# A change to a kernel

A Trainium2 kernel in Tile. Each change is traced through the code before it is run; then its result is given, and at the end why.

## The inputs

From the reference program:

~~~python
D_MODEL = 1024
BATCH = 1
SEQ = 256
DEPTH = 2
DEC_BATCH = 8
DEC_SEQ = 8
PAST_LEN = 2048
PAGE_SIZE = 128
GLA_HEADS = 4
GLA_DK = D_MODEL // 8
GLA_DV = D_MODEL // 4
GLA_GATE_RANK = 16
GLA_GATE_NORM = 16.0
GLA_CHUNK = 64
RWKV_HEAD = 64
RWKV_HEADS = D_MODEL // RWKV_HEAD
RWKV_WIDTH = RWKV_HEADS * RWKV_HEAD
RWKV_DECAY_LORA = 64
RWKV_A_LORA = 64
RWKV_G_LORA = 128
RWKV_GN_EPS = 64e-5
LRU_WIDTH = D_MODEL
LRU_BLOCKS = 8
LRU_BLOCK = LRU_WIDTH // LRU_BLOCKS
LRU_C = 8.0
CONV_W = 4
SSD_INNER = D_MODEL
SSD_HEADDIM = 64
SSD_HEADS = SSD_INNER // SSD_HEADDIM
SSD_GROUPS = 2
SSD_STATE = 128
SSD_CHUNK = 64
SSD_CONV_CH = SSD_INNER + 2 * SSD_GROUPS * SSD_STATE
D_FF = -(-8 * D_MODEL // (3 * 256)) * 256
NORM_EPS = 1e-6
GLA_COLS = 2 * GLA_HEADS * GLA_DK + 2 * GLA_HEADS * GLA_DV + GLA_GATE_RANK
RWKV_COLS = 3 * RWKV_WIDTH + RWKV_DECAY_LORA + RWKV_A_LORA + RWKV_G_LORA
IN0 = GLA_COLS + RWKV_COLS
MIX0 = GLA_HEADS * GLA_DV + RWKV_WIDTH
~~~

The reference program's inputs, by name, type and shape:

~~~text
x_prompt: float32 [1, 256, 1024]
x_sample: float32 [8, 8, 1024]
state_gla: float32 [8, 4, 128, 256]
state_rwkv: float32 [8, 16, 64, 64]
state_rwkv_shift: float32 [8, 3328]
state_lru: float32 [8, 1024]
state_lru_conv: float32 [8, 3, 1024]
state_ssd: float32 [8, 16, 64, 128]
state_ssd_conv: float32 [8, 3, 1536]
w_in0: float32 [1024, 6416]
gla_w_a2: float32 [16, 512]
gla_b_a: float32 [512]
gla_g_norm: float32 [256]
rwkv_mu: float32 [3328]
rwkv_w0: float32 [1024]
rwkv_w2: float32 [64, 1024]
rwkv_a0: float32 [1024]
rwkv_a2: float32 [64, 1024]
rwkv_g2: float32 [128, 1024]
rwkv_k_k: float32 [1024]
rwkv_k_a: float32 [1024]
rwkv_r_k: float32 [16, 64]
rwkv_ln_w: float32 [1024]
rwkv_ln_b: float32 [1024]
w_out0: float32 [2048, 1024]
w_in1: float32 [1024, 4624]
lru_conv_w: float32 [4, 1024]
lru_conv_b: float32 [1024]
lru_w_r: float32 [8, 128, 128]
lru_b_r: float32 [8, 128]
lru_w_i: float32 [8, 128, 128]
lru_b_i: float32 [8, 128]
lru_lambda: float32 [1024]
ssd_conv_w: float32 [4, 1536]
ssd_conv_b: float32 [1536]
ssd_dt_bias: float32 [16]
ssd_a_log: float32 [16]
ssd_d: float32 [16]
ssd_norm_w: float32 [1024]
w_out1: float32 [2048, 1024]
g_mix: float32 [2, 1024]
g_ffn: float32 [2, 1024]
w_ffn_gate: float32 [2, 1024, 2816]
w_ffn_up: float32 [2, 1024, 2816]
w_ffn_down: float32 [2, 2816, 1024]
g_final: float32 [1024]
~~~

## The kernel

This version passes the check below. Parts that the changes do not touch are left out, as marked.

~~~python
import math
from contextlib import ExitStack
import concourse.bass as bass
import concourse.tile as tile
from concourse import mybir
from concourse._compat import with_exitstack
from concourse.masks import make_identity
F32 = mybir.dt.float32
F32R = mybir.dt.float32r
I32 = mybir.dt.int32
AF = mybir.ActivationFunctionType
OP = mybir.AluOpType
AX = mybir.AxisListType
PSUM = bass.MemoryType.PSUM
P = 128
D = 1024
KD = 8
NP_ = 256
NS = 64
NT = 320
NB = 8
DFF = 2816
KF = DFF // P
R0 = 3088
GAMMA = math.exp(-0.5)
LNEXP = "natural_log_exp_and_others"
class Net:
    def __init__(self, ctx, tc, A, O):
        self.ctx, self.tc, self.nc, self.A, self.O = ctx, tc, tc.nc, A, O
        self.n = 0
        self.cst = ctx.enter_context(tc.tile_pool(name="cst", bufs=1))
        self.wp = ctx.enter_context(tc.tile_pool(name="wp", bufs=1))
        self.xp = ctx.enter_context(tc.tile_pool(name="xp", bufs=1))
        self.sp = ctx.enter_context(tc.tile_pool(name="sp", bufs=1))
        self.ps = ctx.enter_context(tc.tile_pool(name="ps", bufs=1, space=PSUM))
        self.dr = ctx.enter_context(tc.tile_pool(name="dr", bufs=1, space=bass.MemoryType.DRAM))
        self.NSP = 8
        self.dq = self.nc.sync
# ... lines 39 to 42 left out
    def t(self, pool, shape, tag, bufs=1, dt=F32):
        return pool.tile(list(shape), dt, name=self.nm(tag), tag=tag, bufs=bufs)
    def acc(self):
        return self.t(self.ps, [P, 512], "acc", self.NACC)
    def mx(self):
        return self.t(self.ps, [P, 512], "mx", self.NMX)
# ... lines 49 to 57 left out
    def act(self, out, in_, f, scale=1.0, bias=None):
        if bias is None:
            self.nc.scalar.activation(out, in_, f, scale=scale)
        else:
            self.nc.scalar.activation(out, in_, f, scale=scale, bias=bias)
    def tt(self, out, a, b, op, eng=None):
        (eng or self.nc.vector).tensor_tensor(out, a, b, op=op)
    def stt(self, out, a, s, b, op0, op1):
        self.nc.vector.scalar_tensor_tensor(out, a, s, b, op0=op0, op1=op1)
    def mm(self, out, l, r, start=True, stop=True):
        self.nc.tensor.matmul(out, l, r, start=start, stop=stop)
    def tr(self, out, in_):
        k = in_.shape[0]
        self.nc.tensor.transpose(out, in_, self.ident[:k, :k])
# ... lines 72 to 74 left out
    def consts(self):
        nc, c = self.nc, self.cst
        self.ident = self.t(c, [P, P], "ident")
        make_identity(nc, self.ident)
        self.one = self.t(c, [P, 1], "one")
        nc.gpsimd.memset(self.one, 1.0)
        self.ones = self.t(c, [P, P], "ones")
        nc.gpsimd.memset(self.ones, 1.0)
        self.eps = {}
        for v in (1e-6, 1e-5, 64e-5):
# ... lines 85 to 90 stand in the diff
        raw = self.t(pool, [rows, P], tag + "r")
        at, r = {}, 0
        for name, ap, n in specs:
            self.dq.dma_start(out=raw[r:r + n, :], in_=ap)
            at[name] = (r, n)
            r += n
        ps = self.mx()
        self.tr(ps[:, :rows], raw[:rows, :])
        col = self.t(pool, [P, rows], tag + "c")
        nc.vector.tensor_copy(col, ps[:, :rows])
        return {k: col[:, a:a + n] for k, (a, n) in at.items()}
    def split(self, src):
        s = self.t(self.sp, [P, 2, NT], "sp", self.NSP, F32R)
        self.act(s[:, 0, :], src, AF.Copy)
        self.tt(s[:, 1, :], src, s[:, 0, :].bitcast(F32), OP.subtract)
        return s
    def wload(self, w, r0, nk, c0, nc_):
        raw = self.t(self.wp, [P, 8, P], "wraw", 3)
        hi = self.t(self.wp, [P, 8, P], "whi", 2, F32R)
        lo = self.t(self.wp, [P, 8, P], "wlo", 2, F32R)
# ... lines 111 to 115 left out
    def lin(self, acc, w, r0, xs, c0, nc_=P, start=True, stop=True):
        n = len(xs)
        for k0 in range(0, n, 8):
            nk = min(8, n - k0)
            hi, lo = self.wload(w, r0 + k0 * P, nk, c0, nc_)
            for k in range(nk):
                x = xs[k0 + k]
                a = start and k0 + k == 0
                z = stop and k0 + k == n - 1
                o = acc[:nc_, :NT]
                self.mm(o, hi[:, k, :nc_], x[:, 0, :], a, False)
                self.mm(o, hi[:, k, :nc_], x[:, 1, :], False, False)
                self.mm(o, lo[:, k, :nc_], x[:, 0, :], False, z)
    def rstd(self, sq, n, eps, out):
        ps = self.mx()
        for i, s in enumerate(sq):
# ... lines 132 to 187 stand in the diff
                hid.append(z)
            for m in range(KD):
                ad = self.acc()
                self.lin(ad, wd, 0, hid, m * P)
                self.tt(self.x[:, m, :], self.x[:, m, :], ad[:, :NT], OP.add)
    def out_proj(self, w, chunks, xd=None):
        for i in range(0, len(chunks), 8):
            xs = [self.split(c) for _, c in chunks[i:i + 8]]
# ... lines 196 to 203 left out
    def final(self, g):
        nc, O = self.nc, self.O
        with self.tc.tile_pool(name="fin", bufs=1) as p:
            ssum = self.t(p, [P, NT], "nsum", 1)
            for c in range(KD):
                if c == 0:
                    self.act(ssum, self.x[:, c, :], AF.Square)
                else:
                    sq = self.t(p, [P, NT], "nsq", 2)
# ... lines 213 to 234 left out
    def masks0(self, pool):
# ... lines 236 to 251 left out
        bo = self.t(pool, [P, P], "bones")
        nc.gpsimd.memset(bo, 0.0)
        for b in (0, 64):
# ... lines 255 to 261 stand in the diff
                x = e[r:r + 32]
                self.sel(x, [[1, 32], [-1, 8]], -16 * (r // 64) - 8 * d, 0, 1.0, OP.not_equal)
                self.sel(x, [[0, 32], [0, 8]], -16 if d else 15, 1 if d else -1)
        self.tt(self.eye, self.eye, e1, OP.add, nc.gpsimd)
        self.rst = self.t(pool, [P, NT], "rst")
        nc.gpsimd.memset(self.rst, 1.0)
        nc.gpsimd.memset(self.rst[:, 0:NP_:64], 0.0)
# ... lines 269 to 285 stand in the diff
                sp.append((n, A['rwkv_' + n].rearrange("(n p) -> n p", p=P), 8))
# ... lines 287 to 293 stand in the diff
            self.omu = self.t(p, [P, 26], "omu")
            nc.vector.tensor_scalar(self.omu, p0['mu'], -1.0, 1.0, op0=OP.mult, op1=OP.add)
            self.hw0, self.ha0, self.hka, self.oka = (self.t(p, [P, 8], n) for n in ("hw0", "ha0", "hka", "oka"))
# ... lines 297 to 325 stand in the diff
            self.lora, self.sgl = lora, sg
            mix, gla = [], []
            parts = getattr(self, 'parts', 'rwkv gla out')
            G = self.gla_front(h, W)
            q = self.rwkv_front(0, h, W)
            for i in range(4):
                mix += self.rwkv_back(q)
                if i < 3:
                    q = self.rwkv_front(i + 1, h, W)
                gla += self.gla_head(i, G, h, W)
            self.shift_out()
            if hasattr(self, 'dbg'):
                for i, t in enumerate(gla):
                    nc.sync.dma_start(out=self.dbg[i * P:(i + 1) * P, :], in_=t)
                for i, t in enumerate(mix):
                    nc.sync.dma_start(out=self.dbg[1024 + i * P:1024 + (i + 1) * P, :], in_=t)
# ... lines 342 to 362 stand in the diff
        return self.t(self.m0, [P, 512], "b2", 5)
    def rwkv_front(self, quarter, h, W):
        q = type("Quarter", (), {})()
        q.n = quarter
        t = lambda tag, w, n=1: self.t(self.m0, [P, 2, w], tag, n)
        q.AR = t("AR", 640).rearrange("p m (c a t) -> p m c a t", c=5, a=2)
        q.BKt = t("BKt", 640).rearrange("p m (c k) -> p m c k", c=5)
        q.SV = t("SV", 640).rearrange("p m (c k) -> p m c k", c=5)
        q.G = t("G", 640).rearrange("p m (c h t) -> p m c h t", c=5, h=2)
        q.GA = self.t(self.m0, [P, 64, 32], "GA", 1)
        q.GS = self.t(self.m0, [P, 2, 2, 64], "GS", 1)
# ... lines 374 to 387 stand in the diff
            self.nc.vector.tensor_scalar(kn[:, i, :], z[:, :NT], 1e-24, None, op0=OP.max)
        self.act(kn, kn, AF.Ln)
        self.act(kn, kn, AF.Exp, -0.5)
        for i in range(2):
            self.rwkv_pair(q, quarter * 2 + i, i, h, W, kr[i], kn[:, i, :])
# ... lines 393 to 397 left out
        return self.rwkv_norm(q)
    def rwkv_pair(self, q, m, i, h, W, kr, kn):
# ... lines 400 to 426 stand in the diff
        IW, Wp = cu, sg
        nc.vector.tensor_copy(q.wc[:, i, 0:4], Wt[:, 63:NP_:64])
# ... lines 429 to 445 stand in the diff
        self.stt(r, r, col('r_k'), kr, OP.mult, OP.mult)
        z = self.mx()
        self.mm(z[:, :NT], self.bones, r)
        self.tt(q.bv[:, i, :], z[:, :NT], v, OP.mult)
        for lo, n in ((0, 4), (4, 1)):
            z = self.mx()
            for c in range(lo, lo + n):
                self.tr(z[:, (c - lo) * P:(c - lo + 1) * P], BK[:, c, :, :].rearrange("p a t -> p (a t)"))
# ... lines 454 to 458 left out
        for lo, n in ((0, 4), (4, 1)):
# ... lines 460 to 494 left out
    def rwkv_inverse_s(self, q):
# ... lines 496 to 499 left out
        us, U, X, xr, T = (t[:64, 0:32], t[:32, 64:128], t[:32, 128:192], t[:, 192:208], t[:32, 256:320])
        nc.vector.tensor_reduce(us.rearrange("p (g t) -> p g t", t=8),
                                q.GS[0:64].rearrange("p m h (b t) -> p (m h) t b", t=8), axis=AX.X, op=OP.add)
        self.dq.dma_start(out=usd.rearrange("m h s t -> s (m h) t"), in_=us.rearrange("p (g t) -> p g t", t=8))
        self.dq.dma_start(out=U, in_=usd.rearrange("m h (b s) t -> (m h b) (s t)", s=8))
        v = lambda x: x.rearrange("p (s t) -> p s t", t=8)
        self.solve(v(U), v(X), T, 8)
        self.dq.dma_start(out=xsd.rearrange("m h (b s) t -> (m h b) (s t)", s=8), in_=X)
# ... lines 508 to 515 left out
    def rwkv_inverse(self, q):
        nc = self.nc
        U = self.t(self.m0, [P, 32, 32], "U", 1)
        X = self.t(self.m0, [P, 32, 8], "X", 1)
        T = self.t(self.m0, [P, 256], "T", 1)
# ... lines 521 to 532 left out
        XT = U.rearrange("p t s -> p (t s)")[:, :256].rearrange("p (t g) -> p t g", g=32)
        nc.vector.transpose(XT, X.rearrange("p s t -> p t s"))
        q.Tt = Tt = self.t(self.m0, [P, 2, 4, 64], "Tt", 1)
        for a in range(2):
            for b in range(2):
                src = XT[a * 64 + b * 32:a * 64 + b * 32 + 32].rearrange("p t (b g h) -> p h g b t", b=2, h=2)
# ... lines 539 to 582 left out
    def rwkv_prompt(self, q):
        nc = self.nc
        S = None
        for c in range(4):
# ... lines 587 to 606 left out
            if c:
                tmp = self.t(self.m0, [P, 2, 64], "rw", 2)
# ... lines 609 to 618 left out
        self.dq.dma_start(out=self.O[3][0, q.n * 4:q.n * 4 + 4].rearrange("h v k -> v h k"),
                            in_=o.rearrange("v (h k) -> v h k", k=64))
    def rwkv_sample(self, q):
        nc, A, O = self.nc, self.A, self.O
# ... lines 623 to 682 left out
    def rwkv_norm(self, q):
        nc, p0 = self.nc, self.p0
        yc, sq = (self.t(self.m0, [P, 2, NT], "fn", 2) for _ in range(2))
# ... lines 686 to 697 left out
        for i in range(2):
# ... lines 699 to 703 left out
            wg = self.t(self.m0, [P, P], "wg", 1)
# ... lines 705 to 726 left out
    def stack(self, src, first):
        t = self.g1_(F32R)
        v = t[:, :256].rearrange("p (b a t) -> p b a t", b=NB, a=4)
        hi, lo = (v[:, :, 0::2], v[:, :, 1::2]) if first else (v[:, :, 0:2], v[:, :, 2:4])
# ... lines 731 to 733 left out
        for a in range(2):
            self.tt(lo[:, :, a], s, hi[:, :, 0].bitcast(F32), OP.subtract)
        return t
    def g1_(self, dt=F32):
        return self.t(self.m0, [P, NT], "gg", self.NG1, dt)
    def gla_front(self, h, W):
        nc, A, O, p0 = self.nc, self.A, self.O, self.p0
        self.masks_gla(self.l0)
        hgn = self.t(self.l0, [P, 2], "hgn")
# ... lines 743 to 751 stand in the diff
            z = self.mx()
            ba = p0['b_a'][:, i:i + 1]
            self.mm(z[:, :NT], a2[:, i * P:(i + 1) * P], al)
# ... lines 755 to 762 left out
    def gla_head(self, i, G, h, W):
        nc, A, O = self.nc, self.A, self.O
        b, hgn = G
        b = b[:, i]
        E1, E2, E3 = self.g1_(), self.g1_(), self.g1_()
        self.act(E1, b, AF.Exp, 1.0 / 16)
        self.act(E2, b, AF.Exp, -1.0 / 16)
        for lo, hi, n, l in ((0, NP_, 4, 64), (NP_, NT, NB, 8)):
            x = b[:, lo:hi].rearrange("p (c t) -> p c t", t=l)
            self.tt(E3[:, lo:hi].rearrange("p (c t) -> p c t", t=l), x[:, :, l - 1:l].to_broadcast([P, n, l]), x,
# ... lines 773 to 785 stand in the diff
        self.mm(z[:64, NP_:NT], kd[:, NP_:NT], qd[:, NP_:NT])
        PT = self.PT[i % 2]
        nc.vector.copy_predicated(PT[:, :NP_], self.mkg[:, :NP_], z[:, :NP_])
# ... lines 789 to 798 stand in the diff
        kt = self.t(self.m0, [P, 256], "gkt", 1).rearrange("p (g k) -> p g k", g=2)
        z = self.mx()
        y = self.mx()
        for j in range(2):
            for g in range(2):
                self.tr(z[:, g * 256 + j * P:g * 256 + j * P + P], v[j][:, g * P:(g + 1) * P])
            self.tr(y[:64, j * P:(j + 1) * P], v[j][:, NP_:NT])
        self.act(vt, z.rearrange("p (g v) -> p g v", g=2), AF.Copy)
# ... lines 807 to 834 left out
        self.dq.dma_start(out=O[2][0, i], in_=S[4])
# ... lines 836 to 846 left out
        for b4 in range(4):
            S0 = self.t(self.m0, [P, 2, 256], "S0", 3)
            self.dq.dma_start(out=S0, in_=sd[b4, i])
            for g in range(2):
                c0 = NP_ + (g * 4 + b4) * 8
# ... lines 852 to 862 left out
        for j in range(2):
            self.act(o[j], Z[j][:, :NT], AF.Copy)
        sq = [self.g1_(), self.g1_()]
        for j in range(2):
            self.act(sq[j], o[j], AF.Square)
        self.tt(sq[0], sq[0], sq[1], OP.add, nc.gpsimd)
        r = sq[1]
        self.rstd([sq[0]], 256, 1e-5, r)
        res = []
# ... lines 872 to 882 stand in the diff
    def softplus(self, pool, out, u):
        nc = self.nc
        r, n = u.shape
# ... lines 886 to 925 left out
    def g1(self, dt=F32):
        return self.t(self.m1, [P, NT], "g1", self.NG1, dt)
    NG1, NS4 = 14, 13
    def s4(self):
        return self.t(self.m1, [P, 1024], "s4", self.NS4)
    def conv(self, acc, ch, n, w, b, pad, out):
        nc = self.nc
# ... lines 933 to 977 stand in the diff
            self.masks1(p)
            self.hbr, self.hbi, self.hnw = (self.t(p, [P, 8], n) for n in ("hbr", "hbi", "hnw"))
            for dst, n in ((self.hbr, 'br'), (self.hbi, 'bi'), (self.hnw, 'nw')):
                nc.vector.tensor_scalar(dst, p1[n], 0.5, None, op0=OP.mult)
            nl, pl = self.t(p, [P, 8], "nl"), self.t(p, [P, 8], "pl")
            with tc.tile_pool(name="spl", bufs=1) as q:
                nc.vector.tensor_scalar(nl, p1['lam'], -1.0, None, op0=OP.mult)
# ... lines 985 to 988 left out
            v16 = self.t(p, [16, 2], "v16")
            for i, n in enumerate(('ssd_dt_bias', 'ssd_a_log')):
                self.dq.dma_start(out=v16[:, i:i + 1], in_=A[n].rearrange("(h a) -> h a", a=1))
            self.act(v16[:, 1:2], v16[:, 1:2], AF.Exp)
            nc.vector.tensor_scalar(v16[:, 1:2], v16[:, 1:2], -1.0, None, op0=OP.mult)
            self.v16 = v16
            self.dcol = self.t(p, [P, 8], "dcol")
            for hh in range(2):
                self.dq.dma_start(out=self.dcol[hh * 64:hh * 64 + 64],
                                    in_=A['ssd_d'].rearrange("(m a) -> a m", a=2)[hh].partition_broadcast(64))
# ... lines 999 to 1015 stand in the diff
                s = self.ssd_front(h, W)
            if 'lru' in parts:
                lru = [self.lru_front(n, h, W) for n in range(8)]
                self.lru_out()
            if 'ssd' in parts:
                ssd = self.ssd_back(s, h, W)
# ... lines 1022 to 1024 left out
            if hasattr(self, 'dbg'):
                for i, t in enumerate(lru):
                    nc.sync.dma_start(out=self.dbg[i * P:(i + 1) * P, :], in_=t)
                for i, t in enumerate(ssd):
                    nc.sync.dma_start(out=self.dbg[1024 + i * P:1024 + (i + 1) * P, :], in_=t)
            if 'out' in parts:
                self.out_proj(A['w_out1'], [(0, c) for c in lru] + [(1024, c) for c in ssd])
# ... lines 1032 to 1039 stand in the diff
        for nm_, b in (('lru_w_r', self.hbr), ('lru_w_i', self.hbi)):
            w = self.t(self.m1, [P, P], "lrw", 2)
            self.dq.dma_start(out=w, in_=A[nm_][n])
            z = self.mx()
            self.mm(z[:, :NT], w, xc)
            t = self.g1()
            self.act(t, z[:, :NT], AF.Tanh, 0.5, col(b))
            th.append(t)
        r, i = th
        av, e = self.g1(), self.g1()
        self.act(av, r, AF.Exp, col(self.nl), col(self.nl))
        self.act(r, r, AF.Tanh, col(self.pl), col(self.pl))
        self.act(e, av, AF.Square)
        self.stt(e, e, 1.0, r, OP.add, OP.mult)
        self.act(e, e, AF.Sqrt)
# ... lines 1055 to 1061 stand in the diff
        nc.vector.tensor_tensor_scan(hs, av, i, 0.0, op0=OP.mult, op1=OP.add)
# ... lines 1063 to 1071 stand in the diff
        self.act(s, s, AF.Tanh, 0.044715 * math.sqrt(2.0 / math.pi))
# ... lines 1073 to 1086 stand in the diff
        pl = self.m1
# ... lines 1088 to 1096 stand in the diff
        nc.vector.tensor_tensor_scan(cs, self.rs16, u, 0.0, op0=OP.mult, op1=OP.add)
        nc.vector.tensor_copy(R[32:48], cs)
        cl = u
        for lo, hi, n, l in ((0, NP_, 4, 64), (NP_, NT, NB, 8)):
            x = cs[:, lo:hi].rearrange("p (c t) -> p c t", t=l)
            self.tt(cl[:, lo:hi].rearrange("p (c t) -> p c t", t=l), x[:, :, l - 1:l].to_broadcast([16, n, l]), x,
                    OP.subtract)
# ... lines 1104 to 1110 left out
        self.dq.dma_start(out=csd.rearrange("c h t -> h c t"), in_=cs.rearrange("h (c t) -> h c t", t=64))
        self.dq.dma_start(out=ecd, in_=ec)
        self.dq.dma_start(out=dwd, in_=dw)
# ... lines 1114 to 1119 left out
        self.dq.dma_start(out=q.Ls.rearrange("p h t -> p (h t)"),
                            in_=csd[4].rearrange("h t -> (h t)").partition_broadcast(64))
# ... lines 1122 to 1127 left out
        ps = self.mx()
# ... lines 1129 to 1133 left out
        ps = self.mx()
# ... lines 1135 to 1137 left out
        self.act(dec, ps[:, :64].rearrange("p (c h) -> p c h", c=4), AF.Exp)
        for x, tk, r in ((q.L[0], TK[:, 0, 32:48], P), (q.L[1], TK[:, 1, 32:48], P), (q.Ls, TK[:64, 2, 32:48], 64)):
            self.tt(x, x, tk.unsqueeze(2).to_broadcast([r, 16, 64]), OP.subtract)
# ... lines 1141 to 1148 stand in the diff
            self.act(t, y, AF.Tanh, 0.5)
            o = self.t(pool, [P, NT], tag, bufs)
            self.stt(t, t, 1.0, y, OP.add, OP.mult)
            self.act(o, t, AF.Copy, 0.5)
# ... lines 1153 to 1222 left out
        for hf in range(2):
# ... lines 1224 to 1228 left out
        self.dq.dma_start(out=O[7][0].rearrange("(m a) e s -> (a e) m s", a=2), in_=o)
        return q
    def stack1(self, s, first):
        t = self.g1(F32R)
        v = t[:, :256].rearrange("p (b a t) -> p b a t", b=NB, a=4)
        hi, lo = (v[:, :, 0::2], v[:, :, 1::2]) if first else (v[:, :, 0:2], v[:, :, 2:4])
# ... lines 1235 to 1240 left out
    def ssd_back(self, q, h, W):
        out = []
        for gr in range(2):
            ys, ss = [], None
            for m in range(gr * 4, gr * 4 + 4):
                y = self.ssd_pair(q, m, h, W)
                ys.append(y)
                sq = self.g1()
# ... lines 1249 to 1259 left out
    def ssd_pair(self, q, m, h, W):
        nc, A, O = self.nc, self.A, self.O
        gr = m // 4
        N = self.s4().rearrange("p (b s) -> p b s", b=NB)
        self.dq.dma_start(out=N, in_=A['state_ssd'][:, 2 * m:2 * m + 2].rearrange("b a e s -> (a e) b s"))
        T = self.s4().rearrange("p (b s) -> p b s", b=NB)
        for hf in range(2):
# ... lines 1267 to 1270 left out
        I = self.mx()
# ... lines 1272 to 1274 left out
        for b in range(NB):
            c0 = NP_ + b * 8
# ... lines 1277 to 1300 left out
        st = self.g1(F32R)
        self.act(st[:, :256], z[:, :256], AF.Copy)
        for g in range(2):
            z = self.mx()
            self.mm(z, st[:, g * P:(g + 1) * P], q.Bx[gr][:, g].rearrange("p b s -> p (b s)"))
            for b4 in range(4):
                b = g * 4 + b4
# ... lines 1308 to 1328 stand in the diff
    n.ffn(1, g['f1'])
    n.final(g['fin'])
_INS = ['x_prompt', 'x_sample', 'state_gla', 'state_rwkv', 'state_rwkv_shift', 'state_lru', 'state_lru_conv',
        'state_ssd', 'state_ssd_conv', 'w_in0', 'gla_w_a2', 'gla_b_a', 'gla_g_norm', 'rwkv_mu', 'rwkv_w0',
        'rwkv_w2', 'rwkv_a0', 'rwkv_a2', 'rwkv_g2', 'rwkv_k_k', 'rwkv_k_a', 'rwkv_r_k', 'rwkv_ln_w', 'rwkv_ln_b',
        'w_out0', 'w_in1', 'lru_conv_w', 'lru_conv_b', 'lru_w_r', 'lru_b_r', 'lru_w_i', 'lru_b_i', 'lru_lambda',
        'ssd_conv_w', 'ssd_conv_b', 'ssd_dt_bias', 'ssd_a_log', 'ssd_d', 'ssd_norm_w', 'w_out1', 'g_mix', 'g_ffn',
# ... lines 1336 to 1339 left out
def kernel(**inputs):
# ... lines 1341 to 1344 left out
    arrays, A, O = {}, {}, []
    for name in _INS:
        a = _np.ascontiguousarray(inputs[name])
        arrays[f"in_{name}_dram"] = a
        A[name] = nc.dram_tensor(f"in_{name}_dram", a.shape, mybir.dt.from_np(a.dtype), kind="ExternalInput").ap()
    for i, shape in enumerate(_OUTS):
        O.append(nc.dram_tensor(f"out_{i}_dram", shape, F32, kind="ExternalOutput").ap())
# ... lines 1352 to 1355 left out
~~~

## The check

Each version is built for the chip and then run in the instruction-level simulator with its race detector on. The run must end, and the outputs must be finite and agree with the reference within bounds. A version can fail by a data race, a semaphore race, a deadlock, NaN or inf, wrong values, a read of memory that it has not written, or a refusal by the build. The simulator fills memory that was never written with NaN and refuses most reads of bytes that still belong to an earlier tile. Tile gives a tile its slot at its first write; tiles of one tag take their slots in the order in which the code first writes them, while other ready work may be reordered; a deadlock over slots is found when the kernel is built.

## Change 1, to the kernel above

~~~diff
--- before.py
+++ after.py
@@ -85,6 +85,27 @@
             e = self.t(c, [P, 1], f"eps{len(self.eps)}")
             nc.gpsimd.memset(e, v)
             self.eps[v] = e
+    def rows_in(self, out, rows):
+        ps = self.mx()
+        n = rows.shape[0]
+        for r0 in range(0, n, P):
+            k = min(P, n - r0)
+            s = self.t(self.cst, [P, P], "rows", 3)
+            self.dq.dma_start(out=s[:k], in_=rows[r0:r0 + k])
+            self.tr(ps[:, r0:r0 + k], s[:k])
+        self.nc.vector.tensor_copy(out, ps[:, :n])
+    def rows_out(self, cols, *dst):
+        n = cols.shape[1]
+        for r0 in range(0, n, P):
+            k = min(P, n - r0)
+            ps = self.mx()
+            self.tr(ps[:k, :P], cols[:, r0:r0 + k])
+            s = self.t(self.cst, [P, P], "rows", 3)
+            self.nc.vector.tensor_copy(s[:k], ps[:k, :P])
+            for c0, rows in dst:
+                lo, hi = max(r0, c0), min(r0 + k, c0 + rows.shape[0])
+                if lo < hi:
+                    self.dq.dma_start(out=rows[lo - c0:hi - c0], in_=s[lo - r0:hi - r0])
     def params(self, pool, tag, specs):
         nc = self.nc
         rows = sum(s[2] for s in specs)
@@ -132,56 +153,75 @@
             self.mm(ps[:, :NT], self.ones, s, i == 0, i == len(sq) - 1)
         self.act(out, ps[:, :NT], AF.Ln, 1.0 / n, self.eps[eps])
         self.act(out, out, AF.Exp, -0.5)
-    def norm(self, pool, x, g):
+    def norm(self, tmp, x, g, room, first):
         nc = self.nc
-        ssum = self.t(pool, [P, NT], "nsum", 1)
+        h = type("Normed", (), {})()
+        h.raw, h.first, h.tmp = [], first, tmp
+        ssum = tmp()
         for c in range(KD):
+            s = room()
+            self.act(s[:, 0, :], x[:, c, :], AF.Copy, g[:, c:c + 1])
+            self.stt(s[:, 1, :], x[:, c, :], g[:, c:c + 1], s[:, 0, :].bitcast(F32), OP.mult, OP.subtract)
+            h.raw.append(s)
             if c == 0:
                 self.act(ssum, x[:, c, :], AF.Square)
             else:
-                sq = self.t(pool, [P, NT], "nsq", 2)
+                sq = tmp()
                 self.act(sq, x[:, c, :], AF.Square)
                 if c < KD - 1:
                     self.tt(ssum, ssum, sq, OP.add, nc.gpsimd)
-        r = self.t(pool, [P, NT], "nr", 1)
-        self.rstd([ssum, sq], D, 1e-6, r)
-        out = []
+        h.r = tmp()
+        self.rstd([ssum, sq], D, 1e-6, h.r)
+        h.x = []
         for c in range(KD):
-            h = self.t(pool, [P, NT], "nh", 2)
-            self.stt(h, x[:, c, :], g[:, c:c + 1], r, OP.mult, OP.mult)
-            out.append(self.split(h))
-        return out
+            t = tmp()
+            self.stt(t, x[:, c, :], g[:, c:c + 1], h.r, OP.mult, OP.mult)
+            h.x.append(self.split(t))
+        return h
+    def proj(self, h, w, c0, n=P):
+        a = self.acc()
+        if h.first == 0:
+            self.lin(a, w, 0, h.x, c0, n)
+            return a[:n, :NT]
+        h.first -= 1
+        self.lin(a, w, 0, h.raw, c0, n)
+        t = h.tmp()[:n]
+        self.tt(t, a[:n, :NT], h.r[:n], OP.mult)
+        return t
     def new_x(self):
         return self.t(self.xp, [P, KD, NT], "x")
-    def load_x(self):
+    def load_x(self, pool):
         nc, A = self.nc, self.A
         self.x = self.new_x()
-        with self.tc.tile_pool(name="xin", bufs=1) as p:
-            raws = []
+        raws = []
+        for hf in range(2):
             for g, (src, n) in enumerate(((A['x_prompt'][0, 0:128, :], 128), (A['x_prompt'][0, 128:256, :], 128),
                                           (A['x_sample'].rearrange("b t d -> (b t) d"), 64))):
-                r = self.t(p, [P, D], f"xin{g}")
-                nc.sync.dma_start(out=r[:n, :], in_=src)
+                r = self.t(pool, [P, 512], f"xin{g}", 2)
+                nc.sync.dma_start(out=r[:n, :], in_=src[:, hf * 512:hf * 512 + 512])
                 raws.append((r, n))
-            for c in range(KD):
-                ps = self.acc()
-                for g, (r, n) in enumerate(raws):
-                    self.tr(ps[:, g * P:g * P + n], r[:n, c * P:(c + 1) * P])
-                nc.vector.tensor_copy(self.x[:, c, :], ps[:, :NT])
+        return raws
+    def turn_x(self, raws):
+        for c in range(KD):
+            ps = self.acc()
+            for g in range(3):
+                r, n = raws[c // 4 * 3 + g]
+                self.tr(ps[:, g * P:g * P + n], r[:n, c % 4 * P:(c % 4 + 1) * P])
+            self.nc.vector.tensor_copy(self.x[:, c, :], ps[:, :NT])
     def ffn(self, layer, g):
         nc, A = self.nc, self.A
         wg, wu, wd = (A[n][layer] for n in ('w_ffn_gate', 'w_ffn_up', 'w_ffn_down'))
         with self.tc.tile_pool(name=f"ffn{layer}", bufs=1) as p:
-            h = self.norm(p, self.x, g)
+            h = self.norm(lambda: self.t(p, [P, NT], "ft", 8), self.x, g,
+                          lambda: self.t(p, [P, 2, NT], "fr", 8, F32R), 4)
             hid = []
             for m in range(KF):
-                ag, au = self.acc(), self.acc()
-                self.lin(ag, wg, 0, h, m * P)
-                self.lin(au, wu, 0, h, m * P)
+                ag = self.proj(h, wg, m * P)
+                au = self.proj(h, wu, m * P)
                 s = self.t(p, [P, NT], "fs", 2)
-                self.act(s, ag[:, :NT], AF.Silu)
+                self.act(s, ag, AF.Silu)
                 y = self.t(p, [P, NT], "fy", 2)
-                self.tt(y, s, au[:, :NT], OP.mult)
+                self.tt(y, s, au, OP.mult)
                 z = self.t(p, [P, 2, NT], "fz", KF, F32R)
                 self.act(z[:, 0, :], y, AF.Copy)
                 self.tt(z[:, 1, :], y, z[:, 0, :].bitcast(F32), OP.subtract)
@@ -255,7 +295,7 @@
             nc.gpsimd.memset(bo[b:b + 64, b:b + 64], 1.0)
         self.bones = bo
         self.eye = self.t(pool, [P, 32, 8], "eye")
-        e1 = self.t(self.sp, [P, 640], "sp", self.NSP)[:, :256].rearrange("p (s c) -> p s c", c=8)
+        e1 = self.t(self.m0, [P, 256], "T", 1).rearrange("p (s c) -> p s c", c=8)
         for d, e in enumerate((self.eye, e1)):
             nc.gpsimd.memset(e, 0.0)
             for r in range(0, P, 32):
@@ -269,17 +309,23 @@
         nc.gpsimd.memset(self.rst[:, NP_::8], 0.0)
     def mix_shift(self, acc, ch, dst):
         mu = self.p0['mu'][:, ch:ch + 1]
-        self.act(dst, acc[:, :NT], AF.Copy, self.omu[:, ch:ch + 1])
+        self.act(dst, acc, AF.Copy, self.omu[:, ch:ch + 1])
         self.stt(dst[:, 1:NP_], acc[:, 0:NP_ - 1], mu, dst[:, 1:NP_], OP.mult, OP.add)
         d3 = dst[:, NP_:NT].rearrange("p (b t) -> p b t", t=8)
         a3 = acc[:, NP_:NT].rearrange("p (b t) -> p b t", t=8)
         self.stt(d3[:, :, 1:], a3[:, :, :7], mu, d3[:, :, 1:], OP.mult, OP.add)
-        self.stt(d3[:, :, 0], self.shT[:, ch, :], mu, d3[:, :, 0], OP.mult, OP.add)
+        self.stt(d3[:, :, 0], self.shT[:, :, ch], mu, d3[:, :, 0], OP.mult, OP.add)
         self.nc.vector.tensor_copy(self.shg[:, :, ch], acc[:, 255:NT:8])
     def layer0(self):
         nc, A, O, tc = self.nc, self.A, self.O, self.tc
         with ExitStack() as cx:
             self.l0 = p = cx.enter_context(tc.tile_pool(name="l0", bufs=1))
+            self.m0 = cx.enter_context(tc.tile_pool(name="m0", bufs=1))
+            room = []
+            for n in ("AR", "BKt", "SV", "G"):
+                t = self.t(self.m0, [P, 4, NT], n, 1, F32R)
+                room += [t[:, 0:2], t[:, 2:4]]
+            h = self.norm(self.g1_, self.x, self.g['m0'], lambda: room.pop(0), 2)
             f = lambda n, k: (n, A[n].rearrange("(n p) -> n p", p=P), k)
             sp = [('mu', A['rwkv_mu'].rearrange("(n p) -> n p", p=P), 26)]
             for n in ('w0', 'a0', 'k_k', 'k_a', 'ln_w', 'ln_b'):
@@ -287,7 +333,6 @@
             sp.append(('r_k', A['rwkv_r_k'].rearrange("(n a) k -> n (a k)", a=2), 8))
             sp.append(('b_a', A['gla_b_a'].rearrange("(n p) -> n p", p=P), 4))
             sp.append(('g_n', A['gla_g_norm'].rearrange("(n p) -> n p", p=P), 2))
-            sp.append(('g', A['g_mix'][0].rearrange("(n p) -> n p", p=P), 8))
             self.p0 = self.params(p, "p0", sp)
             self.masks0(p)
             p0 = self.p0
@@ -297,29 +342,18 @@
             for dst, n in ((self.hw0, 'w0'), (self.ha0, 'a0'), (self.hka, 'k_a')):
                 nc.vector.tensor_scalar(dst, p0[n], 0.5, None, op0=OP.mult)
             nc.vector.tensor_scalar(self.oka, p0['k_a'], -0.5, 1.0, op0=OP.mult, op1=OP.add)
-            self.shT = self.t(p, [P, 26, 8], "shT")
+            self.shT = self.t(p, [P, 8, 26], "shT")
+            self.rows_in(self.shT.rearrange("p b c -> p (b c)"), A['state_rwkv_shift'].rearrange("b (c p) -> (b c) p", p=P))
             self.shg = self.t(p, [P, 9, 26], "shg")
-            with tc.tile_pool(name="shl", bufs=1) as q:
-                s = self.t(q, [8, 26 * P], "shl")
-                self.dq.dma_start(out=s, in_=A['state_rwkv_shift'])
-                ps = self.mx()
-                for ch in range(26):
-                    self.tr(ps[:, ch * 8:ch * 8 + 8], s[:, ch * P:(ch + 1) * P])
-                nc.vector.tensor_copy(self.shT.rearrange("p a b -> p (a b)"), ps[:, :208])
-            with tc.tile_pool(name="n0", bufs=1) as q:
-                h = self.norm(q, self.x, p0['g'])
             xd = self.t(self.dr, [P, KD, NT], "xd")
             nc.sync.dma_start(out=xd, in_=self.x)
             self.bv = self.new_x()
             W = A['w_in0']
             C0 = R0 + 3072
-            self.m0 = cx.enter_context(tc.tile_pool(name="m0", bufs=1))
             lora = self.t(p, [P, NT], "lora")
             sg = self.t(p, [P, NT], "sgl")
             for i, dst in enumerate((lora, sg)):
-                a = self.acc()
-                self.lin(a, W, 0, h, C0 + i * P)
-                self.mix_shift(a, 24 + i, dst)
+                self.mix_shift(self.proj(h, W, C0 + i * P), 24 + i, dst)
             self.act(lora[0:64], lora[0:64], AF.Tanh)
             self.act(sg, sg, AF.Tanh, 0.5)
             nc.vector.tensor_scalar(sg, sg, 0.5, 0.5, op0=OP.mult, op1=OP.add)
@@ -342,21 +376,11 @@
             if 'out' in parts:
                 self.out_proj(A['w_out0'], [(1024, c) for c in mix] + [(0, c) for c in gla], xd)
     def shift_out(self):
-        nc, O = self.nc, self.O
-        s = self.shg.rearrange("p j c -> p (j c)")
-        ps = self.mx()
-        st = self.vp()[:104].rearrange("p (a b) -> p a b", a=3)
-        for i, (lo, n) in enumerate(((26, 104), (130, 104), (0, 26))):
-            self.tr(ps[:n, i * P:(i + 1) * P], s[:, lo:lo + n])
-        nc.vector.tensor_copy(st[:, 0:2, :], ps[:104, 0:256].rearrange("p (a b) -> p a b", a=2))
-        nc.vector.tensor_copy(st[:26, 2, :], ps[:26, 256:384])
-        dst = O[11].rearrange("b (c p) -> (b c) p", p=P)
-        self.dq.dma_start(out=dst[0:104], in_=st[:, 0, :])
-        self.dq.dma_start(out=dst[104:208], in_=st[:, 1, :])
-        self.dq.dma_start(out=O[4].rearrange("b (c p) -> (b c) p", p=P), in_=st[:26, 2, :])
-    NF1, NG1 = 11, 11
-    def f1(self):
-        return self.t(self.m0, [P, NT], "f1", self.NF1)
+        v = lambda o: o.rearrange("b (c p) -> (b c) p", p=P)
+        self.rows_out(self.shg.rearrange("p j c -> p (j c)"), (0, v(self.O[4])), (26, v(self.O[11])))
+    NG1 = 11
+    def f1(self, role, bufs=1):
+        return self.t(self.m0, [P, NT], role, bufs)
     def vp(self):
         return self.t(self.m0, [P, 384], "vp", 2)
     def b2(self):
@@ -374,14 +398,12 @@
         q.BV = t("BV", 320).rearrange("p m (c v) -> p m c v", c=5)
         q.bv = self.bv[:, 2 * quarter:2 * quarter + 2]
         q.wc = t("wc", 12)
-        kr = [self.f1(), self.f1()]
+        kr = [self.f1("kr", 2), self.f1("kr", 2)]
         kn = t("kn", 320)
         for i in range(2):
             m = quarter * 2 + i
-            a = self.acc()
-            self.lin(a, W, 0, h, R0 + (8 + m) * P)
-            self.mix_shift(a, 8 + m, kr[i])
-            sq = self.f1()
+            self.mix_shift(self.proj(h, W, R0 + (8 + m) * P), 8 + m, kr[i])
+            sq = self.f1("kk")
             self.act(sq, kr[i], AF.Square, self.p0['k_k'][:, m:m + 1])
             z = self.mx()
             self.mm(z[:, :NT], self.bones, sq)
@@ -400,27 +422,25 @@
         nc, p0 = self.nc, self.p0
         col = lambda n: p0[n][:, m:m + 1]
         c5 = lambda ap: ap.rearrange("p (c t) -> p c t", t=64)
-        r = self.f1()
+        r = self.f1("r", 2)
         vp = self.vp()
         nc.gpsimd.memset(vp[:, 0:64], 0.0)
         v = vp[:, 64:384]
         for dst, ch in ((r, m), (v, 16 + m)):
-            a = self.acc()
-            self.lin(a, W, 0, h, R0 + ch * P)
-            self.mix_shift(a, ch, dst)
+            self.mix_shift(self.proj(h, W, R0 + ch * P), ch, dst)
         cs = slice(m * P, (m + 1) * P)
         wa = self.t(self.m0, [P, P], "wl", 2)
         self.dq.dma_start(out=wa[0:64], in_=self.A['rwkv_w2'][:, cs])
         self.dq.dma_start(out=wa[64:128], in_=self.A['rwkv_a2'][:, cs])
         z = self.mx()
         self.mm(z[:, :NT], wa[0:64], self.lora[0:64])
-        sg = self.f1()
+        sg = self.f1("sg", 2)
         self.act(sg, z[:, :NT], AF.Tanh, 0.5, self.hw0[:, m:m + 1])
         nc.vector.tensor_scalar(sg, sg, 0.5, 0.5, op0=OP.mult, op1=OP.add)
-        cu = self.f1()
+        cu = self.f1("cu", 2)
         nc.vector.tensor_tensor_scan(cu, self.rst, sg, 0.0, op0=OP.mult, op1=OP.add)
         self.tt(sg, cu, sg, OP.subtract, nc.gpsimd)
-        Wt = self.f1()
+        Wt = self.f1("Wt")
         self.act(Wt, cu, AF.Exp, -GAMMA)
         self.act(cu, cu, AF.Exp, GAMMA)
         self.act(sg, sg, AF.Exp, -GAMMA)
@@ -429,17 +449,16 @@
         nc.vector.tensor_copy(q.wc[:, i, 4:12], Wt[:, NP_ + 7:NT:8])
         z = self.mx()
         self.mm(z[:, :NT], wa[64:128], self.lora[64:128])
-        a = self.f1()
+        a = self.f1("a")
         self.act(a, z[:, :NT], AF.Tanh, 0.5, self.ha0[:, m:m + 1])
-        kk = self.f1()
+        kk = self.f1("kk")
         self.stt(kk, kr, col('k_k'), kn, OP.mult, OP.mult)
-        f = self.f1()
-        self.act(f, a, AF.Identity, self.hka[:, m:m + 1], self.oka[:, m:m + 1])
-        self.tt(kr, kr, f, OP.mult)
         BK = self.t(self.m0, [P, 640], "BK", 2).rearrange("p (c a t) -> p c a t", c=5, a=2)
         self.tt(q.AR[:, i, :, 0, :], c5(kk), c5(Wp), OP.mult)
         self.tt(q.AR[:, i, :, 1, :], c5(r), c5(Wt), OP.mult)
         self.stt(kk, a, 1.0, kk, OP.add, OP.mult)
+        self.act(a, a, AF.Identity, self.hka[:, m:m + 1], self.oka[:, m:m + 1])
+        self.tt(kr, kr, a, OP.mult)
         self.stt(kk, kk, 0.5, IW, OP.mult, OP.mult)
         nc.gpsimd.tensor_copy(BK[:, :, 0, :], c5(kk))
         self.tt(BK[:, :, 1, :], c5(kr), c5(IW), OP.mult)
@@ -743,9 +762,7 @@
         nc.vector.tensor_scalar(hgn, p0['g_n'], 0.5, None, op0=OP.mult)
         a2, al = self.t(self.l0, [16, 512], "ga2"), self.t(self.l0, [16, NT], "gal")
         self.dq.dma_start(out=a2, in_=A['gla_w_a2'])
-        a = self.acc()
-        self.lin(a, W, 0, h, 2048, 16)
-        self.act(al, a[:16, :NT], AF.Copy)
+        self.act(al, self.proj(h, W, 2048, 16), AF.Copy)
         b = self.t(self.m0, [P, 4, NT], "gb")
         M = [self.g1_() for _ in range(4)]
         for i in range(4):
@@ -773,13 +790,11 @@
                     OP.subtract, nc.gpsimd)
         self.act(E3, E3, AF.Exp, 1.0 / 16)
         qd, kd, kc = self.g1_(), self.g1_(), self.g1_()
-        a = self.acc()
-        self.lin(a, W, 0, h, i * P)
-        self.stt(qd, a[:, :NT], P ** -0.5, E1, OP.mult, OP.mult)
-        a = self.acc()
-        self.lin(a, W, 0, h, 512 + i * P)
-        self.tt(kd, a[:, :NT], E2, OP.mult)
-        self.tt(kc, a[:, :NT], E3, OP.mult)
+        a = self.proj(h, W, i * P)
+        self.stt(qd, a, P ** -0.5, E1, OP.mult, OP.mult)
+        a = self.proj(h, W, 512 + i * P)
+        self.tt(kd, a, E2, OP.mult)
+        self.tt(kc, a, E3, OP.mult)
         z = self.mx()
         for g in range(2):
             self.mm(z[:, g * P:(g + 1) * P], kd[:, g * P:(g + 1) * P], qd[:, g * P:(g + 1) * P])
@@ -789,10 +804,8 @@
         nc.vector.copy_predicated(PT[:64, NP_:NT], self.mkg[:64, NP_:NT], z[:64, NP_:NT])
         v = []
         for j in range(2):
-            a = self.acc()
-            self.lin(a, W, 0, h, 1024 + i * 256 + j * P)
             t = self.g1_()
-            self.act(t, a[:, :NT], AF.Copy)
+            self.act(t, self.proj(h, W, 1024 + i * 256 + j * P), AF.Copy)
             v.append(t)
         vt = self.t(self.m0, [P, 512], "gvt", 1).rearrange("p (g v) -> p g v", g=2)
         vs = self.g1_()[:, :256]
@@ -872,11 +885,10 @@
         for j in range(2):
             t = o[j]
             self.stt(t, t, hgn[:, j:j + 1], r, OP.mult, OP.mult)
-            a = self.acc()
-            self.lin(a, W, 0, h, 2064 + i * 256 + j * P)
+            a = self.proj(h, W, 2064 + i * 256 + j * P)
             th = self.g1_()
-            self.act(th, a[:, :NT], AF.Tanh, 0.5)
-            self.stt(th, th, 1.0, a[:, :NT], OP.add, OP.mult)
+            self.act(th, a, AF.Tanh, 0.5)
+            self.stt(th, th, 1.0, a, OP.add, OP.mult)
             self.tt(t, t, th, OP.mult)
             res.append(t)
         return res
@@ -933,45 +945,37 @@
         tap = lambda j: w[:, j * n + ch:j * n + ch + 1]
         self.act(pad[:, ch, 0:8, 3:11], acc[:, NP_:NT].rearrange("p (b t) -> p b t", t=8), AF.Copy)
         nc.vector.tensor_copy(pad[:, ch, 8, 8:11], acc[:, NP_ - 3:NP_])
-        self.act(out, acc[:, :NT], AF.Identity, tap(3), b[:, ch:ch + 1])
+        self.act(out, acc, AF.Identity, tap(3), b[:, ch:ch + 1])
         o3 = out[:, NP_:NT].rearrange("p (b t) -> p b t", t=8)
         for j in range(1, 4):
             self.stt(out[:, j:NP_], acc[:, 0:NP_ - j], tap(3 - j), out[:, j:NP_], OP.mult, OP.add)
             self.stt(o3, pad[:, ch, 0:8, 3 - j:11 - j], tap(3 - j), o3, OP.mult, OP.add)
     def pad_in(self, state, n, tag):
-        nc = self.nc
         pad = self.t(self.l1, [P, n, 9, 11], tag)
-        with self.tc.tile_pool(name=tag + "l", bufs=1) as q:
-            s = self.t(q, [24, n * P], tag + "l")
-            self.dq.dma_start(out=s, in_=state.rearrange("b j c -> (b j) c"))
-            ps = self.mx()
-            for ch in range(n):
-                self.tr(ps[:, ch * 24:ch * 24 + 24], s[:, ch * P:(ch + 1) * P])
-            nc.vector.tensor_copy(pad[:, :, 0:8, 0:3], ps[:, :n * 24].rearrange("p (c b j) -> p c b j", c=n, j=3))
+        st = self.t(self.l1, [P, 24 * n], tag + "s")
+        self.rows_in(st, state.rearrange("b j (c p) -> (b j c) p", p=P))
+        self.nc.gpsimd.tensor_copy(pad[:, :, 0:8, 0:3], st.rearrange("p (b j c) -> p c b j", j=3, c=n))
         return pad
     def pad_out(self, pad, n, prompt, sample, tag):
-        nc = self.nc
-        for c0 in range(0, n, 4):
-            o = self.t(self.l1, [27, 512], "pdq", 2)
-            ps = self.mx()
-            t = self.t(self.l1, [P, 4, 27], "pdo", 2)
-            nc.vector.tensor_copy(t.rearrange("p c (b j) -> p c b j", j=3), pad[:, c0:c0 + 4, :, 8:11])
-            for c in range(4):
-                self.tr(ps[:27, c * P:(c + 1) * P], t[:, c, :])
-            self.act(o, ps[:27, :], AF.Copy)
-            cs = slice(c0 * P, (c0 + 4) * P)
-            self.dq.dma_start(out=sample.rearrange("b j c -> (b j) c")[:, cs], in_=o[:24, :])
-            self.dq.dma_start(out=prompt.rearrange("b j c -> (b j) c")[:, cs], in_=o[24:27, :])
+        st = self.t(self.l1, [P, 27 * n], tag)
+        v = st.rearrange("p (b j c) -> p b j c", j=3, c=n)
+        self.nc.gpsimd.tensor_copy(v, pad[:, :, :, 8:11].rearrange("p c b j -> p b j c"))
+        r = lambda o: o.rearrange("b j (c p) -> (b j c) p", p=P)
+        self.rows_out(st, (0, r(sample)), (24 * n, r(prompt)))
     def layer1(self):
         nc, A, O, tc = self.nc, self.A, self.O, self.tc
         with ExitStack() as cx:
             self.l1 = p = cx.enter_context(tc.tile_pool(name="l1", bufs=1))
+            self.m1 = cx.enter_context(tc.tile_pool(name="m1", bufs=1))
+            room = []
+            for _ in range(8):
+                room.append(self.t(self.m1, [P, 1024], "s4", self.NS4, F32R)[:, :640].rearrange("p (a t) -> p a t", a=2))
+            h = self.norm(self.g1, self.x, self.g['m1'], lambda: room.pop(0), 2)
             rows = lambda n: A[n].rearrange("(n p) -> n p", p=P)
             flat = lambda n: A[n].rearrange("a (n p) -> (a n) p", p=P)
             p1 = self.params(p, "p1", [('lw', flat('lru_conv_w'), 32), ('lb', rows('lru_conv_b'), 8),
                                        ('br', A['lru_b_r'], 8), ('bi', A['lru_b_i'], 8),
-                                       ('lam', rows('lru_lambda'), 8),
-                                       ('g', A['g_mix'][1].rearrange("(n p) -> n p", p=P), 8)])
+                                       ('lam', rows('lru_lambda'), 8)])
             p1.update(self.params(p, "p2", [('sw', flat('ssd_conv_w'), 48), ('sb', rows('ssd_conv_b'), 12),
                                             ('nw', rows('ssd_norm_w'), 8)]))
             self.p1 = p1
@@ -999,17 +1003,8 @@
             self.lpad = self.pad_in(A['state_lru_conv'], 8, "lpad")
             self.spad = self.pad_in(A['state_ssd_conv'], 12, "spad")
             self.lsT, self.lsg = self.t(p, [P, 8, 8], "lsT"), self.t(p, [P, 9, 8], "lsg")
-            with tc.tile_pool(name="lsl", bufs=1) as q:
-                s = self.t(q, [8, D], "lsl")
-                self.dq.dma_start(out=s, in_=A['state_lru'])
-                ps = self.mx()
-                for n in range(8):
-                    self.tr(ps[:, n * 8:n * 8 + 8], s[:, n * P:(n + 1) * P])
-                nc.vector.tensor_copy(self.lsT.rearrange("p a b -> p (a b)"), ps[:, :64])
-            with tc.tile_pool(name="n1", bufs=1) as q:
-                h = self.norm(q, self.x, p1['g'])
+            self.rows_in(self.lsT.rearrange("p b n -> p (b n)"), A['state_lru'].rearrange("b (n p) -> (b n) p", p=P))
             W = A['w_in1']
-            self.m1 = cx.enter_context(tc.tile_pool(name="m1", bufs=1))
             parts = getattr(self, 'parts', 'ssd lru out')
             ssd, lru = [], []
             if 'ssd' in parts:
@@ -1032,8 +1027,7 @@
     def lru_front(self, n, h, W):
         nc, A, p1 = self.nc, self.A, self.p1
         col = lambda t: t[:, n:n + 1]
-        a = self.acc()
-        self.lin(a, W, 0, h, 1024 + n * P)
+        a = self.proj(h, W, 1024 + n * P)
         xc = self.g1()
         self.conv(a, n, 8, p1['lw'], p1['lb'], self.lpad, xc)
         th = []
@@ -1055,7 +1049,7 @@
         self.stt(i, i, 1.0, xc, OP.add, OP.mult)
         self.stt(i, i, 0.5, e, OP.mult, OP.mult)
         t8 = self.t(self.m1, [P, 8], "t8", 2)
-        self.tt(t8, av[:, NP_::8], self.lsT[:, n, :], OP.mult)
+        self.tt(t8, av[:, NP_::8], self.lsT[:, :, n], OP.mult)
         self.tt(i[:, NP_::8], i[:, NP_::8], t8, OP.add)
         nc.vector.memset(av[:, NP_::8], 0.0)
         hs = self.t(self.l1, [P, NT], "mo", 8)
@@ -1063,9 +1057,8 @@
         nc.vector.tensor_copy(self.lsg[:, :, n], hs[:, 255:NT:8])
         return hs
     def lru_gate(self, n, hs, h, W):
-        a = self.acc()
-        self.lin(a, W, 0, h, n * P)
-        x = a[:, :NT]
+        a = self.proj(h, W, n * P)
+        x = a
         s = self.g1()
         self.act(s, x, AF.Square)
         self.stt(s, s, 1.0 / 0.044715, x, OP.add, OP.mult)
@@ -1073,14 +1066,10 @@
         self.stt(s, s, 1.0, x, OP.add, OP.mult)
         self.stt(hs, s, 0.5, hs, OP.mult, OP.mult)
     def lru_out(self):
-        nc, O = self.nc, self.O
+        O = self.O
         self.pad_out(self.lpad, 8, O[6], O[13], "lpo")
-        ps = self.mx()
-        self.tr(ps[:72, :P], self.lsg.rearrange("p j n -> p (j n)"))
-        o = self.t(self.l1, [72, P], "lso")
-        self.act(o, ps[:72, :P], AF.Copy)
-        self.dq.dma_start(out=O[5].rearrange("b (n p) -> (b n) p", p=P), in_=o[0:8])
-        self.dq.dma_start(out=O[12].rearrange("b (n p) -> (b n) p", p=P), in_=o[8:72])
+        v = lambda o: o.rearrange("b (n p) -> (b n) p", p=P)
+        self.rows_out(self.lsg.rearrange("p j n -> p (j n)"), (0, v(O[5])), (8, v(O[12])))
     def ssd_front(self, h, W):
         nc, A, O, p1 = self.nc, self.A, self.O, self.p1
         q = type("Ssd", (), {})()
@@ -1088,9 +1077,8 @@
         R = self.t(pl, [96, NT], "R3")
         nc.gpsimd.memset(R, 0.0)
         u = self.g1()[:16]
-        a = self.acc()
-        self.lin(a, W, 0, h, 4608, 16)
-        self.act(u, a[:16, :NT], AF.Identity, 1.0, self.v16[:, 0:1])
+        a = self.proj(h, W, 4608, 16)
+        self.act(u, a, AF.Identity, 1.0, self.v16[:, 0:1])
         self.softplus(lambda r, n: self.g1()[:r, :n], R[0:16], u)
         nc.vector.tensor_scalar(u, R[0:16], self.v16[:, 1:2], None, op0=OP.mult)
         cs = self.g1()[:16]
@@ -1141,8 +1129,7 @@
             nc.vector.tensor_scalar(x, x, 0.0, None, op0=OP.min)
             self.act(x, x, AF.Exp)
         def silu(ch, pool, tag, bufs):
-            a = self.acc()
-            self.lin(a, W, 0, h, 3072 + ch * P)
+            a = self.proj(h, W, 3072 + ch * P)
             y = self.g1()
             self.conv(a, ch, 12, p1['sw'], p1['sb'], self.spad, y)
             t = self.g1()
@@ -1308,21 +1295,24 @@
                 e = NP_ + 8 * b + 7
                 self.stt(N[:, b, :], N[:, b, :], q.CE[:, m, e:e + 1], z[:, b4 * P:(b4 + 1) * P], OP.mult, OP.add)
         self.dq.dma_start(out=O[14][:, 2 * m:2 * m + 2].rearrange("b a e s -> (a e) b s"), in_=N)
-        a = self.acc()
-        self.lin(a, W, 0, h, 2048 + m * P)
+        a = self.proj(h, W, 2048 + m * P)
         th = self.g1()
-        self.act(th, a[:, :NT], AF.Tanh, 0.5)
-        self.stt(th, th, 1.0, a[:, :NT], OP.add, OP.mult)
+        self.act(th, a, AF.Tanh, 0.5)
+        self.stt(th, th, 1.0, a, OP.add, OP.mult)
         self.tt(y, y, th, OP.mult)
         return y
 @with_exitstack
 def body(ctx, tc, A, O):
     n = Net(ctx, tc, A, O)
-    n.consts()
-    g = n.params(n.cst, "pg", [('f0', A['g_ffn'][0].rearrange("(n p) -> n p", p=P), 8),
-                               ('f1', A['g_ffn'][1].rearrange("(n p) -> n p", p=P), 8),
-                               ('fin', A['g_final'].rearrange("(n p) -> n p", p=P), 8)])
-    n.load_x()
+    vec = lambda t: t.rearrange("(n p) -> n p", p=P)
+    with tc.tile_pool(name="xin", bufs=1) as p:
+        raws = n.load_x(p)
+        n.consts()
+        g = n.params(n.cst, "pg", [('m0', vec(A['g_mix'][0]), 8), ('m1', vec(A['g_mix'][1]), 8),
+                                   ('f0', vec(A['g_ffn'][0]), 8), ('f1', vec(A['g_ffn'][1]), 8),
+                                   ('fin', vec(A['g_final']), 8)])
+        n.g = g
+        n.turn_x(raws)
     n.layer0()
     n.ffn(0, g['f0'])
     n.layer1()
~~~

### Trace

1. Hunks in order.
- `rows_in`, `rows_out`: new; tag "rows" (cst, 3 slots, [128,128]), PSUM "mx".
- `norm`: takes `tmp` and `room`; builds an unnormalised split `h.raw`, `h.r`, `h.x`. `proj` wraps `lin`.
- `load_x`/`turn_x`: tags xin0..2, 2 slots of [128,512].
- `ffn`: tags "ft" (8) and "fr" (8, F32R), `first`=4.
- `masks0`: `e1` moves from tag "sp" to m0 tag "T".
- `mix_shift`: `acc` has width NT; `shT` is indexed [b, ch].
- `layer0`: m0 opens early; `room` comes from tags AR, BKt, SV, G; `tmp` is "gg" (14); `first`=2; `shT` via `rows_in`.
- `shift_out`: via `rows_out`. `f1` gets one tag per role.
- `rwkv_front`, `rwkv_pair`: roles kr(2), kk(1), r(2), sg(2), cu(2), Wt(1), a(1); `f` is folded into `a`.
- gla, conv, lru and ssd call sites use `proj`.
- `pad_in`/`pad_out`, `lsT`, `lru_out`: via the rows helpers.
- `layer1`: m1 opens early; `room` comes from "s4" (13); `tmp` is "g1" (14); `first`=2.
- `body`: gains m0, m1 move into "pg".

2. Slots of "ft" in `ffn` (8). The writes in code order are:
- `ssum` #1, `sq` #2..#8, `h.r` #9, `t` #10..#17, proj temps #18..#21.
- `ssum` and #8 live until the `rstd` matmuls. #2..#7 free after their gpsimd adds, so #9 finds a slot.
- `h.r` lives until the fourth raw proj. Each `t` frees after its `split`.

Can `split` block on "sp" (8 slots)? Its earlier holders are the previous `out_proj`'s splits, whose readers do not depend on `ffn`. #18 and #19 free after Silu and the `y` multiply. At most four tiles are long-lived, so this closes. "gg" (14) and "g1" (14) carry the same sequence with more slots. "fr" holds 8 tiles in 8 slots.

3. `room` in layer0. Each tile is [128,4,320] F32R, 5120 B, equal to the later [128,2,640] fp32 tile of that tag. All four are read by the two raw projs, `self.proj(h, W, C0 + i * P)` for i=0,1, after which `h.first` is 0. `q.AR`'s first write waits for their release. Those projs need wload, "acc", `h.r` and a "gg" slot, and none of these waits on `rwkv_front`. Proj i=0 gives `t` = raw·r, since r is per token and equal on all partitions (ones matmul), which matches `lin(x·g·r)` up to rounding.

4. `room` in layer1. Eight of 13 "s4" slots are taken until both raw projs finish. Both lie in `ssd_front`: column 4608 (n=16), then the first `silu`. Between them stand `q.L`, `q.Ls` and lines 1104 to 1137, partly left out, so the "s4" tiles taken there cannot be counted. Would more than five deadlock? The second proj reads only `h.raw`, weights, `h.r`, an "acc" and a "g1" slot, so it is ready work that may be reordered ahead, unless hidden "acc" or "g1" tiles precede it and wait on "s4". The visible PSUM tiles there are `self.mx()`. For n=16, `t = h.tmp()[:16]`, `a[:16,:NT]` and `h.r[:16]` all start at partition 0.

5. Role tag "kk", one slot. In `rwkv_front`, `sq`(i=0) is freed by the `bones` matmul, then `sq`(i=1) takes the slot. Pair 0's `kk` needs `kn`, which comes after both. Its last reader is `nc.gpsimd.tensor_copy(BK[:, :, 0, :], c5(kk))`, and pair 1's `kk` follows. The next quarter's `sq` waits only for that copy. "Wt" frees after `q.AR[:, i, :, 1, :]`. That write waits on the previous quarter's AR, and `rwkv_back(q)` precedes `rwkv_front(i + 1)` in the loop. "kr" has two tiles per quarter, both dead after the pairs. No cycle forms.

6. Folding `f`. Before: `kk=(a+1)·kk` used the tanh `a`, and `f=a·hka+oka`, `kr*=f`. After: the `stt` reads `a` first, then `act(a, a, Identity…)` and `kr*=a`. The first `kk` uses the original `kr`. The two AR writes do not read `kr`. `BK[:, :, 1, :]` and the `r_k` line read the scaled `kr`, as before. The values are equal. Lines 454 onward are left out.

7. `rows_in`.
- `shT`: 208 rows in (b c) order. Trips are r0=0,k=128 and r0=128,k=80, filling `ps[:, :208]`. `shT` is [128,8,26], read as `[:, :, ch]`, which matches.
- Pads: 192 rows (128+64) and 288 rows (128+128+32), under 512 columns. `st` in "(b j c)" order is viewed as p c b j, shape [128,n,8,3], equal to `pad[:, :, 0:8, 0:3]`. Both operands have three free dims, in SBUF, on gpsimd, within the same partitions.
- `lsT`: 64 rows in (b n) order, read as `[:, :, n]`.
- `tr` uses `ident[:k,:k]` and reads only the loaded `s[:k]`.

8. `rows_out`.
- `shg`, 234 columns. Trip 0: O[4] rows 0:26 from s[0:26], O[11] rows 0:102 from s[26:128]. Trip 128 (k=106): O[11] rows 102:208 from s[0:106]. Coverage is complete.
- `lpad`, 216 columns: sample 0:128, then 128:192, then prompt 0:24 from s[64:88].
- `spad`, 324 columns: the third trip has k=68, sample 256:288, prompt from s[32:68].
- `lsg`, 72 columns: split 0:8 and 8:72.
- `pad[..., 8, 8:11]` is written by `conv`, the b=8 block lands last, and that is the prompt.

9. Operands. `act(s[:,0,:], x, AF.Copy, g[:, c:c+1])` combines a pointer scale (as with `omu`) and an F32R output (as in `split`). The `stt` into F32R has both SBUF inputs at partition 0. With `acc` in SBUF in `mix_shift` and `conv`, every input also starts at partition 0. In `proj`, the `tt` has one PSUM input, which respects the one-PSUM-input limit on the Trainium skill's page "PSUM — Partial Sum Buffer". Slicing `acc[:, 255:NT:8]` of a 320-wide view gives 9 columns.

10. `turn_x`. `raws` is ordered hf·3+g. c=0 takes index g, columns 0:128; c=5 takes 3+g, columns 128:256; c=7 takes 384:512. Each xin tag has two tiles in two slots, and `ident` is written before the first transpose. `e1` on "T" is released after the `eye` add, well before the `T` of `rwkv_inverse`.

11. Space.
- ffn: "fz" 22×2560=56320, "fr" 20480, "ft" 10240, fs and fy 5120, total 92160 B against 67840 before. Global pools visible: wp 28672, xp 10240, sp 20480, cst about 3.5 KiB. The sum is about 155 KB, well under 208 KiB.
- m0: the role tags take 11 slots (2+1+2+2+2+1+1), the same as the old `NF1`=11.
- l1: adds 768+1152+864+1296=4080 B and drops pdq, pdo and lso, 4096+864+512.
- cst: grows by 1536 B for "rows". The layer totals depend on lines left out and cannot be formed.

12. Weighing. No printed line produces a race, a stale read or a wrong index. The open risks, in order, are an "s4" shortage in layer1 (step 4), the 1.5 KiB growth against unknown headroom, and builder acceptance of the F32R `stt`. The riskiest new access is the reuse of AR/BKt/SV/G by `room`, closed by `h.first -= 1` reaching 0 in the lora loop before `rwkv_front`. The forecast is a pass.

Verdict before the run: it passes the check (chance of passing: 62 in 100).

### Result

The version passed the check.

## Why change 1 passed

A near version deadlocked:

~~~text
DeadlockException: Deadlock detected!
Tile sp_63_284 (needed by I-302, InstMemset from kernel.py::300) is waiting for a slot of tag 'sp' of pool 'sp' (bufs=8); all of that tag's slots are held by sp_40_210, sp_42_215, sp_44_220, sp_46_225, sp_48_230, sp_50_235, sp_52_240, sp_54_245.
Tile wg_265_1366 (needed by I-1367, InstDMACopy from kernel.py::724) is waiting for a slot of tag 'wg' of pool 'm0' (bufs=1); all of that tag's slots are held by wg_263_1359.
Tile S0_403_2056 (needed by I-2057, InstDMACopy from kernel.py::862) is waiting for a slot of tag 'S0' of pool 'm0' (bufs=3); all of that tag's slots are held by S0_397_2020, S0_399_2032, S0_401_2044.
[cut]
~~~

From that version to this one:

~~~diff
--- before.py
+++ after.py
@@ -296,5 +296,5 @@
         self.bones = bo
         self.eye = self.t(pool, [P, 32, 8], "eye")
-        e1 = self.t(self.sp, [P, 640], "sp", self.NSP)[:, :256].rearrange("p (s c) -> p s c", c=8)
+        e1 = self.t(self.m0, [P, 256], "T", 1).rearrange("p (s c) -> p s c", c=8)
         for d, e in enumerate((self.eye, e1)):
             nc.gpsimd.memset(e, 0.0)
~~~

`norm` now runs before `self.masks0(p)` in `layer0`. Its last loop, `h.x.append(self.split(t))`, makes KD = 8 tiles of tag "sp", and `self.NSP = 8`. With `h.first` at 0 every `proj` reads `h.x`, so all eight slots stay held until the layer's last `proj` call.

Tile's rule decides the case: a tile gets its slot at its first write, and tiles of one tag are first written in code order. An `e1` on "sp" would be a ninth tile behind those eight. The first `Tile` line of the message shows this: sp_63_284, needed by I-302, an InstMemset matching `nc.gpsimd.memset(e, 0.0)`, waits on eight holders.

`self.eye` is finished only by the add with `e1`. Its readers are not printed. Likely the rwkv back half needs it, while the results of the next quarter's projections go on into single-slot tiles such as `q.AR` that free only after that back half. The "wg" and "S0" waits are likely downstream. That build gave no program.

The line that keeps this version right is `e1 = self.t(self.m0, [P, 256], "T", 1)`. No earlier printed tile uses "T", and `e1` is released after the add, before the `T` of `rwkv_inverse`. In the original kernel `masks0` came before `norm`, so `e1` held an "sp" slot first and gave it back. A chip run: not run.

The trace in hindsight. The trace missed the tightest place. Step 10 cleared `e1` on "T" correctly but never asked why it left "sp". Step 2 counted "sp" only for `ffn`, not the eight `h.x` tiles held through `layer0`, so step 12 ranked `room` as riskiest. Steps 2, 3, 5, 7 and 8 carried the pass.

Step 11 is false in "against 67840 before": 56320 + 5120 + six norm slots of 1280 (7680) gives 69120.

Step 4 rested on left-out lines of `ssd_front`, step 11 on unknown layer totals, and step 9 partly on likeness to `omu` and `split`. The result settles the "s4" slots, the space and the build's acceptance of the F32R `stt`.

To carry over. When a change moves a block earlier so that its long-lived tiles fill every slot of a tag, list each later tile of that tag in code order. Check that none is needed before those holders are released.
